# A change to a kernel

A Trainium2 kernel in raw Bass. Each change is traced through the code before it is run; then its result is given, and at the end why.

## The inputs

From the reference program:

~~~python
D_MODEL = 2048
BATCH = 1
SEQ = 256
DEPTH = 1
N_MEM = 256
NORM_EPS = 1e-6
SSD_WIDTH = D_MODEL // 2
SSD_HEAD_DIM = 64
SSD_HEADS = SSD_WIDTH // SSD_HEAD_DIM
SSD_GROUPS = 2
SSD_HEADS_PER_GROUP = SSD_HEADS // SSD_GROUPS
SSD_STATE = 128
SSD_CONV = 4
SSD_CHUNK = 128
SSD_CONV_DIM = SSD_WIDTH + 2 * SSD_GROUPS * SSD_STATE
SSD_IN = SSD_WIDTH + SSD_CONV_DIM + SSD_HEADS
RWKV_WIDTH = D_MODEL - SSD_WIDTH
RWKV_HEAD_DIM = 64
RWKV_HEADS = RWKV_WIDTH // RWKV_HEAD_DIM
RWKV_DECAY_RANK = 96
RWKV_AAA_RANK = 96
RWKV_GATE_RANK = 256
RWKV_IN = 3 * RWKV_WIDTH + RWKV_DECAY_RANK + RWKV_AAA_RANK + RWKV_GATE_RANK
RWKV_LN_EPS = 64e-5
MIX_WIDTH = SSD_WIDTH + RWKV_WIDTH
D_IN = SSD_IN + RWKV_IN
XATTN_HEADS = 4
XATTN_HEAD_DIM = D_MODEL // XATTN_HEADS
D_FF = 4 * D_MODEL
N_Q_HEADS = 16
N_KV_HEADS = 2
HEAD_DIM = 64
Q_PER_KV = N_Q_HEADS // N_KV_HEADS
WINDOW = 128
BLOCK = 128
ATTN_WIDTH = N_Q_HEADS * HEAD_DIM
KV_WIDTH = N_KV_HEADS * HEAD_DIM
SSM_GROUP = 16
def setup_inputs(seed=0):
    out = dict(first_inputs(seed))
    for name, value in second_inputs(seed + 1).items():
        if name != "x":
            out[name + "_2"] = value
    return out
def setup_inputs(seed=0):
    import zlib
    import numpy as np
    out = dict(_drawn_inputs(seed))
    spreads = {}
    factors = {'ssd_conv_b': 5.883,
     'ssd_norm_g': 4.377,
     'rwkv_w2': 6.392,
     'rwkv_a0': 3.647,
     'rwkv_k_k': 4.021,
     'rwkv_k_a': 2.707,
     'rwkv_ln_w': 7.649,
     'rwkv_ln_b': 8.0,
     'norm_x_g': 8.0,
     'norm_mem_g': 8.0,
     'norm_ffn_g': 2.973,
     'attn_norm_g_2': 6.805,
     'b_in_2': 4.392,
     'attn_sinks_2': 17.051,
     'ssm_a_re_2': 64.0,
     'ssm_a_im_2': 30.192,
     'ssm_log_dt_2': 37.48,
     'ssm_b_re_2': 41.376,
     'ssm_b_im_2': 46.216,
     'ssm_c_re_2': 42.456,
     'ssm_c_im_2': 42.584,
     'b_glu_2': 8.0,
     'ffn_norm_g_2': 3.642,
     'conv_b_2': 5.382,
     'final_norm_g_2': 7.755}
    for name, (base, spread) in spreads.items():
        noise = np.random.default_rng([zlib.crc32(name.encode()), seed]).standard_normal(out[name].shape)
        drawn = base * np.exp(spread * noise) if base else spread * noise
        out[name] = __import__('jax').numpy.asarray(drawn.astype(out[name].dtype))
    for name, factor in factors.items():
        out[name] = (out[name] * factor).astype(out[name].dtype)
    return out
~~~

## The kernel

This version passes the check below. Parts that the changes do not touch are left out, as marked.

~~~python
from contextlib import ExitStack
from dataclasses import dataclass
import numpy as np
import concourse.bass as bass
from concourse import mybir
F32 = mybir.dt.float32
F32R = mybir.dt.float32r
I32 = mybir.dt.int32
ACT = mybir.ActivationFunctionType
ALU = mybir.AluOpType
AX = mybir.AxisListType
P = 128
T = 256
D = 2048
KT = D // P
EPS = 1e-6
UNIT = 256
# ... lines 18 to 22 left out
CK = 4
RING = 4
RW = 1024 // P
# ... lines 26 to 31 left out
U_TILES = C0 + 2
# ... lines 33 to 35 left out
Q = 128
NCH = T // Q
LEVELS = 7
# ... lines 39 to 47 left out
QT = ST // 4
# ... lines 49 to 51 left out
CONST_COLS = {}
# ... lines 53 to 57 left out
def constants():
    i, j = np.arange(P)[:, None], np.arange(P)[None, :]
    lev = [((i >> (k + 1)) == (j >> (k + 1))) & (((j >> k) & 1) == 1) & (((i >> k) & 1) == 0)
# ... lines 61 to 70 left out
        self.at, self.n = {}, 0
    def add(self, name, cols):
        self.at[name] = (self.n, cols)
        self.n += cols
PARAMS = Params()
# ... lines 76 to 132 left out
def at_least(eng, s, value):
    if not (isinstance(value, int) and value < 1):
        eng.wait_ge(s, value)
# ... lines 136 to 139 left out
class Stream:
# ... lines 141 to 144 left out
        def sem(name):
            return stack.enter_context(nc.semaphore(name))
        self.x = sb("x", [P, KT, T])
        at = BASE + KT * T * 4
# ... lines 149 to 161 left out
        self.work = stack.enter_context(nc.psum_tensor("work", [P, 4, 512], F32))
# ... lines 163 to 183 left out
    def const(self, name, n=P):
        return self.consts[:, CONST_COLS[name]:CONST_COLS[name] + n]
    def par(self, name, i=None, n=1):
        at, cols = PARAMS.at[name]
# ... lines 188 to 194 left out
    def ring(self, stack, tag, parts=True, raw=None):
# ... lines 196 to 198 left out
        place = sb("raw", [P, RING, CK * UNIT])
# ... lines 200 to 239 left out
    def sp(self, eng, ph, skip=0):
# ... lines 241 to 255 left out
    def act(self, eng, phs, aside=None, emit=None, at=None, last=None, finish=True, beside=None):
        at = at or phs[-1]
# ... lines 258 to 286 left out
    def act_split(self, eng, ph, v, j, emit=None, squares=None):
# ... lines 288 to 294 left out
    def act_chunk(self, eng, ph, v, j, k):
# ... lines 296 to 300 left out
        eng.activation(self.hi[:, slot, :], self.raw[:, slot, :], ACT.Copy).then_inc(self.s_hi, 1)
# ... lines 302 to 317 left out
    def act_finish(self, eng, ph, v, s):
# ... lines 319 to 339 left out
        if kind in SPLITS:
            eng.activation(pair(ph.out, v, ph.t0)[:, :, 0, :], self.th[:, s], ACT.Copy).then_inc(done, 1)
# ... lines 342 to 352 left out
    def dve(self, eng, phs, aside=None, at=None, emit=None, last=None, finish=True, beside=None):
        at = at or phs[-1]
# ... lines 355 to 380 left out
    def split_low(self, eng, ph, v, j, k):
# ... lines 382 to 384 left out
        eng.tensor_tensor(self.lo[:, slot, :], self.raw[:, slot, :],
                          self.hi[:, slot, :].bitcast(F32), ALU.subtract).then_inc(self.s_lo, 1)
    def evacuate(self, eng, ph, v, s):
# ... lines 388 to 445 left out
        rs = self.rstd[:].unsqueeze(1).to_broadcast([P, 2, T])
        if kind == "scaled":
            eng.tensor_tensor(pair(ph.out, v, ph.t0), got, rs, ALU.mult).then_inc(self.s_free, 1)
            return
        eng.tensor_tensor(cur, got, rs, ALU.mult).then_inc(self.s_free, 1)
# ... lines 451 to 500 left out
    def pool_finish(self, eng, ph, v, s):
# ... lines 502 to 517 left out
        eng.tensor_tensor(out[:, :, 1, :], self.th[:, s], out[:, :, 0, :].bitcast(F32),
                          ALU.subtract).then_inc(self.s_pool, 1)
    def pe(self, eng, phs, beside=None):
# ... lines 521 to 528 left out
    def unit(self, eng, ph, v, j, beside=None):
# ... lines 530 to 534 left out
        for k in range(ph.nc):
# ... lines 536 to 547 left out
            for t in range(2):
                out = self.acc[:, s, t * T:(t + 1) * T]
                for q in range(CK):
# ... lines 551 to 553 left out
                    if ph.kind == "tok":
                        cols = slice(q * UNIT, (q + 1) * UNIT)
# ... lines 556 to 559 left out
                    else:
                        cols = slice(q * UNIT + t * P, q * UNIT + (t + 1) * P)
# ... lines 562 to 593 left out
    def sem(name):
        taken.append(nc.alloc_semaphore(name=name))
        return taken[-1]
# ... lines 597 to 599 left out
        self.eng, self.s, self.n = eng, s, 0
# ... lines 601 to 604 left out
def over(ap, n):
    return ap.unsqueeze(1).to_broadcast([ap.shape[0], n, ap.shape[1]])
def spread(ap, n):
    return ap.unsqueeze(2).to_broadcast([ap.shape[0], ap.shape[1], n])
def rwkv_prepare(nc, dram, s, u, b, low, lw):
    with ExitStack() as st:
        sem = semaphores(nc, st)
# ... lines 612 to 619 left out
        f1, kk, bb, kr, vt, bt, kt, sfac, xpk, zpk = (b[n] for n in (
# ... lines 621 to 623 left out
        sa, tanh = scr[:, 0:2048], scr[:, 2048:2048 + T]
# ... lines 625 to 633 left out
        cs, ex, kraw, ksq = sem("sums_ready"), sem("exps_ready"), sem("kk_raw"), sem("kk_squared")
# ... lines 635 to 641 left out
        rows = lambda hh: slice(64 * hh, 64 * hh + 64)
        def blocks(eng, c, hh, store):
            bank = (s.work, s.acc)[c][:, 2 * hh:2 * hh + 2, :].rearrange("p b n -> p (b n)")
            bank = bank.rearrange("p (g t n) -> p g t n", t=2, n=P)
            packed = dpk[:].rearrange("p (q g h t) -> p h g t q", g=8, h=2, t=2)[:, hh, 4 * c:4 * c + 4]
# ... lines 647 to 649 left out
        with nc.Block() as block:
            @block.tensor
            def _(eng):
# ... lines 653 to 697 left out
                for i, src in enumerate((bb, u[:, K0:K0 + RW, :])):
                    for j in range(RW):
                        ins = eng.transpose(s.work[:, 2 * i + j // 4, (j % 4) * P:(j % 4 + 1) * P],
                                            src[:, j, 0:Q], s.const("ident"))
                ins.then_inc(tts, 1)
            @block.scalar
            def _(eng):
# ... lines 705 to 711 left out
                eng.activation(sa, kkf, ACT.Square).then_inc(ksq, 1)
# ... lines 713 to 719 left out
                eng.wait_ge(cs, 1)
# ... lines 721 to 726 left out
                eng.activation(vts, s.work[:].rearrange("p a b -> p (a b)"), ACT.Copy).then_inc(vcp, 1)
                for c in range(NCH):
                    eng.wait_ge(scd, c + 1)
                    blocks(eng, c, 1, lambda o, i: eng.activation(o, i, ACT.Copy, scale=-1.0)).then_inc(eva, 1)
                eng.wait_ge(tts, 1)
                eng.activation(bt[:], s.work[:, 0:2, :].rearrange("p a b -> p (a b)"), ACT.Copy)
                eng.activation(kt[:], s.work[:, 2:4, :].rearrange("p a b -> p (a b)"), ACT.Copy)
            @block.vector
            def _(eng):
# ... lines 736 to 741 left out
                for i in range(2 * RW):
                    if i % 4 == 0:
                        eng.wait_ge(sg, i // 4 + 1)
                    ins = eng.tensor_tensor_scan(f1[:, i, 1:Q + 1], s.const("ones"),
                                                 decays[:, i // 2, (i % 2) * Q:(i % 2 + 1) * Q], 0.0, ALU.mult, ALU.add)
                link(ins)
                f4 = f1[:].rearrange("p (j c) q -> p j c q", c=2)
                eng.tensor_tensor(karg[:], f4[:, :, 0, Q], f4[:, :, 0, Q // 2], ALU.subtract)
                link(eng.tensor_copy(mid[:], f1[:, :, Q // 2]))
                eng.tensor_tensor(f1[:], f1[:], spread(mid[:], Q + 1), ALU.subtract)
                eng.tensor_tensor(karg[:], karg[:], mid[:].rearrange("p (j c) -> p j c", c=2)[:, :, 1],
                                  ALU.add).then_inc(cs, 1)
# ... lines 754 to 776 left out
                eng.tensor_tensor(chunks(bbf), chunks(bbf), f2[:, :, 1:Q + 1], ALU.mult)
                for c in range(NCH):
                    ins = eng.tensor_tensor(kr[:, :, c, 0, :], kk[:, :, c * Q:(c + 1) * Q], f4[:, :, c, 0:Q], ALU.mult)
# ... lines 780 to 784 left out
                eng.tensor_tensor(chunks(k), chunks(k), f2[:, :, 1:Q + 1], ALU.mult).then_inc(kht, 1)
                for c in range(NCH):
                    eng.wait_ge(scd, c + 1)
                    blocks(eng, c, 0, lambda o, i: eng.tensor_scalar(o, i, -1.0, None, ALU.mult)).then_inc(evd, 1)
                for c in range(NCH):
                    eng.tensor_tensor(kr[:, :, c, 1, :], u[:, R0:R0 + RW, c * Q:(c + 1) * Q], f4[:, :, c, 1:Q + 1],
# ... lines 791 to 794 left out
                    ins = eng.transpose(tpk[:, 496 * h:496 * h + 512], dpk[:, 512 * h:512 * h + 512])
                    link(ins)
                low_part = tpk[:].rearrange("p (k i j) -> p k i j", k=2, j=32)
                x4 = xs[:].rearrange("p (k i) c -> p k i c", k=2)
                for i in range(1, 16):
                    link(eng.tensor_tensor(tmp[:, :, 0:i, 0:i],
                                           low_part[:, :, i, 0:i].unsqueeze(2).to_broadcast([P, 2, i, i]),
                                           x4[:, :, 0:i, 0:i].rearrange("p k j c -> p k c j"), ALU.mult))
                    link(eng.tensor_reduce(x4[:, :, i, 0:i], tmp[:, :, 0:i, 0:i], AX.X, ALU.add))
                turned = dpk[:].rearrange("p (w c n) -> p w c n", w=2, n=32)
                eng.tensor_copy(turned[:, 0], xs[:].rearrange("p n c -> p c n"))
                for h in range(2):
                    ins = eng.tensor_copy(turned[:, 1, :, 16 * h:16 * h + 16], x4[:, h])
                link(ins)
                eng.transpose(xpk[:], dpk[:, 0:512])
                eng.transpose(zpk[:], dpk[:, 512:1024])
def rwkv_chunks(nc, dram, s, u, b, low, lw):
    FIRST = 4
    NL = LEVELS - FIRST
    with ExitStack() as st:
# ... lines 815 to 843 stand in the diff
                eng.dma_start(low[:], dram["g2"]).then_inc(lw, 16)
            @block.gpsimd
            def _(eng):
                for m in range(4):
# ... lines 848 to 855 stand in the diff
                            n = NL * 2 * m + 2 * (q - FIRST) + gi
# ... lines 857 to 869 stand in the diff
                for m in range(4):
                    xm = xms[m % 2]
                    mask = over(s.consts[:, CONST_COLS["upper"]:CONST_COLS["upper"] + 2 * Q], 4)
                    for n, dst, scored, masked in ((0, ab, sa, ma), (2, cr, sc, mc)):
                        for gi in range(2):
                            it = 2 * m + gi
                            eng.wait_ge(scored, it + 1)
                            at_least(eng, yr, it - 1)
                            eng.tensor_tensor(dst[:, gi].rearrange("p h a q -> p h (a q)"),
                                              banks[gi][:, n:n + 2, :].rearrange("p a (h q) -> p (a h) q", h=2),
                                              mask, ALU.mult).then_inc(masked, 1)
# ... lines 881 to 901 stand in the diff
                        for gi in range(2):
                            it = 2 * m + gi
                            eng.wait_ge(sr, it + 1)
                            for t in range(2):
                                j = 2 * (it % 4) + t
                                for hh in range(2):
                                    ins = eng.tensor_scalar(sp[rows(hh), j, hh, :],
                                                            banks[gi][rows(hh), 2, 64 * t:64 * t + 64],
                                                            sfac[rows(hh), j:j + 1], None, ALU.mult)
                            ins.then_inc(sw, 1)
            @block.scalar
            def _(eng):
                for m in range(4):
                    for q in range(FIRST, LEVELS):
# ... lines 916 to 924 stand in the diff
                                eng.activation(rh[:, gi], banks[gi][:, 0, 0:256], ACT.Copy,
                                               scale=-1.0).then_inc(rc, 1)
                    for gi in range(2):
# ... lines 928 to 934 stand in the diff
                        eng.wait_ge(yr, it + 1)
                        eng.activation(u[:, R0 + 2 * g:R0 + 2 * g + 2, c * Q:(c + 1) * Q],
                                       banks[gi][:, 1, 0:256].rearrange("p (a q) -> p a q", a=2),
                                       ACT.Copy).then_inc(yc, 1)
            @block.tensor
            def _(eng):
                def scores(m, n, src, scored):
                    toks = slice(m // 2 * Q, (m // 2 + 1) * Q)
                    for gi in range(2):
                        it = 2 * m + gi
                        bk = banks[gi]
                        if n == 0:
                            at_least(eng, yc, it - 1)
                        else:
                            at_least(eng, sw, min(it - 1, 4) + 1 if it > 1 else 0)
                        for j, hh, h in heads(it):
                            ins = eng.matmul(bk[:, n + hh, (h % 2) * 2 * Q:(h % 2 + 1) * 2 * Q], src[rows(hh), j, toks],
                                             kr[rows(hh), j, m // 2].rearrange("p a q -> p (a q)"), start=True, stop=True)
                        ins.then_inc(scored, 1)
                def products(m, gi, q):
                    it, bk, xm = 2 * m + gi, banks[gi], xms[m % 2]
                    if q < LEVELS - 1:
                        eng.wait_ge(ltr, (NL - 1) * 2 * m + 2 * (q - FIRST) + gi + 1)
                    if q == FIRST:
                        eng.wait_ge(xi, it + 1)
# ... lines 960 to 971 stand in the diff
                    it, n, bk = 2 * m + gi, NL * 2 * m + 2 * (q - FIRST) + gi, banks[gi]
                    eng.wait_ge(pc, n + 1)
                    if q == FIRST:
                        eng.wait_ge(zi, it + 1)
# ... lines 976 to 991 stand in the diff
                    for j, hh, h in sorted(heads(it)):
                        out = banks[gi][:, 0, column(h):column(h) + 64]
                        if c == 1 and hh == 0:
                            if h == 0:
                                eng.wait_ge(sw, it - 2)
                            eng.matmul(banks[gi][:, 0, column(h):column(h) + 128], kr[:, j, c, 0, :],
                                       sp[:, j].rearrange("p h n -> p (h n)"), start=True, stop=False)
                        hd = 2 * j + hh
                        ins = eng.matmul(out, cr[:, gi, h, 0, :], vt[:, c, 64 * hd:64 * hd + 64],
                                         start=c == 0, stop=c == 0 or hh == 1)
                    ins.then_inc(rr, 1)
                for m in range(4):
                    c = m // 2
                    scores(m, 0, bb, sa)
                    scores(m, 2, u[:, K0:K0 + RW, :], sc)
                    for q in range(FIRST, LEVELS - 1):
                        for gi in range(2):
                            products(m, gi, q)
                        for gi in range(2):
                            joins(m, gi, q)
                    last = LEVELS - 1
                    products(m, 0, last)
                    right_sides(m, 0)
                    products(m, 1, last)
                    joins(m, 0, last)
                    right_sides(m, 1)
                    joins(m, 1, last)
# ... lines 1019 to 1028 stand in the diff
                        eng.wait_ge(uc, it + 1)
                        for j, hh, h in heads(it):
                            hd = 2 * j + hh
                            out = banks[gi][64 * hh:64 * hh + 64, 1, (h % 2) * Q:(h % 2 + 1) * Q]
                            if c == 1:
                                eng.matmul(out, sp[:, j, hh, :], kr[:, j, c, 1, :], start=True, stop=False)
                            eng.matmul(out, us[:, gi, column(h):column(h) + 64], ab[:, gi, h, 1, :], start=c == 0, stop=False)
                            ins = eng.matmul(out, vt[:, c, 64 * hd:64 * hd + 64], cr[:, gi, h, 1, :],
                                             start=False, stop=True)
                        ins.then_inc(yr, 1)
                        if c == 0:
                            for j, hh, h in heads(it):
                                hd = 2 * j + hh
                                out = banks[gi][64 * hh:64 * hh + 64, 2, 64 * (h % 2):64 * (h % 2) + 64]
                                cols = slice(64 * hd, 64 * hd + 64)
                                eng.matmul(out, bt[:, cols], us[:, gi, column(h):column(h) + 64], start=True, stop=False)
                                ins = eng.matmul(out, kt[:, cols], vt[:, 0, cols], start=False, stop=True)
                            ins.then_inc(sr, 1)
def rwkv_output(nc, s, u, b, low, lw, wr):
    with ExitStack() as st:
        sem = semaphores(nc, st)
        g2 = low
        room = alloc(nc, st, "next_room", [P, (NEXT_RING - U_TILES * T - 2 * 1024 - 16 * (Q + 1) - 2 * RW * T)])
# ... lines 1052 to 1055 left out
        flat = lambda t: t.rearrange("p a t -> p (a t)")
        y, bonus = u[:, R0:R0 + RW, :], u[:, V0:V0 + RW, :]
        bones = s.const("half_ones")
# ... lines 1059 to 1063 left out
        cols = lambda q: slice(512 * q, 512 * q + 512)
        mixed = lambda q, part: s.a0[:, RW + 2 * q:RW + 2 * q + 2, part, :]
        with nc.Block() as block:
# ... lines 1067 to 1070 left out
            def _(eng):
# ... lines 1072 to 1078 left out
                for q in range(4):
                    eng.matmul(s.acc[:, q, :], bones, flat(y)[:, cols(q)], start=True, stop=True).then_inc(ms, 1)
                for j in range(RW):
# ... lines 1082 to 1084 left out
                    ins = eng.matmul(s.acc[0:16, 0, 0:T], s.const("sel")[:, 16 * j:16 * j + 16], kk[:, j, :],
# ... lines 1086 to 1090 left out
                for i in range(RW):
                    ins = eng.matmul(slot(s.acc, i), s.const("back", RW * P)[0:16, i * P:(i + 1) * P], inv[:],
# ... lines 1093 to 1102 left out
            def _(eng):
                eng.activation(s.eps[:, 4:5], s.eps[:, 1:2], ACT.Sqrt)
                for q in range(4):
                    eng.wait_ge(md, q + 1)
                    eng.activation(flat(kk[:])[:, cols(q)], flat(yv[:])[:, cols(q)], ACT.Square).then_inc(sq, 1)
# ... lines 1108 to 1110 left out
                for q in range(4):
                    eng.wait_ge(fin, q + 1)
                    eng.activation(mixed(q, 0), yv[:, 2 * q:2 * q + 2, :], ACT.Copy).then_inc(hi, 1)
            @block.vector
            def _(eng):
                link = Link(eng, lk)
                def low_part(q):
                    eng.wait_ge(hi, q + 1)
                    eng.tensor_tensor(mixed(q, 1), yv[:, 2 * q:2 * q + 2, :], mixed(q, 0).bitcast(F32), ALU.subtract)
                for q in range(4):
                    eng.wait_ge(ms, q + 1)
                    eng.scalar_tensor_tensor(out=flat(yv[:])[:, cols(q)], in0=s.acc[:, q, :], scalar=-1.0 / 64,
                                             in1=flat(y)[:, cols(q)], op0=ALU.mult, op1=ALU.add).then_inc(md, 1)
# ... lines 1124 to 1127 left out
                for q in range(4):
                    eng.wait_ge(vb, q + 1)
                    link(eng.tensor_tensor(flat(yv[:])[:, cols(q)], flat(yv[:])[:, cols(q)], s.acc[:, q, :], ALU.mult))
# ... lines 1131 to 1135 left out
                    eng.tensor_tensor(flat(yv[:])[:, cols(q)], flat(yv[:])[:, cols(q)], s.work[:, q, :],
# ... lines 1137 to 1141 left out
def rwkv(nc, dram, s, u, low, lw):
    wr = s.phase("w_out_r", "w_out_r", 8, 2, 2, s.a0[:, 8:16], "acc")
    with ExitStack() as st:
        b = {n: alloc(nc, st, n, shape) for n, shape in (
            ("f1", [P, 2 * RW, Q + 1]), ("kk", [P, RW, T]), ("bb", [P, RW, T]))}
# ... lines 1147 to 1154 left out
class ChunkedScan:
    LEAD = 4
    def __init__(self, nc, st, s, u, sem, wr):
# ... lines 1158 to 1172 left out
        sums = s.work[:, 0, 0:T], s.work[:, 1, 0:T]
        (dtr, lk, axr, exr, ear, dar, decs, decr, xtr, xdr, bcr, bck, str_, stc, dmr, sgr, ecr, elr, mmr, cxr,
         yr, yd, sqr, smr, inr, outr, hir, pk) = (sem(n) for n in (
# ... lines 1176 to 1181 left out
        flat = lambda t: t.rearrange("p a t -> p (a t)")
        def ssd_y(eng, it):
# ... lines 1184 to 1194 left out
            ins.then_inc(yr, 1)
# ... lines 1196 to 1200 left out
        def segment(eng, it):
# ... lines 1202 to 1214 left out
            eng.matmul(segments[gi], s.const("lower"), rhs, start=True, stop=True).then_inc(sgr, 1)
        def tensor(eng, n):
# ... lines 1217 to 1229 left out
            elif n == 2:
                eng.wait_ge(dar, 1)
                eng.matmul(s.work[:, 3, 0:NH], s.const("lower"), da[:, 0, :], start=True, stop=True).then_inc(decs, 1)
# ... lines 1233 to 1253 left out
        def scalar(eng):
# ... lines 1255 to 1260 left out
            eng.activation(flat(btok[:]), s.work[:, 2, 0:2 * P], ACT.Copy).then_inc(bck, 1)
# ... lines 1262 to 1267 left out
            eng.activation(stt[:], s.work[:, 2:4, :].rearrange("p a b -> p (a b)"), ACT.Copy).then_inc(stc, 1)
# ... lines 1269 to 1287 left out
            for g in range(2):
                eng.wait_ge(outr, 3 + g)
                eng.activation(s.a0[:, 4 * g:4 * g + 4, 0, :], ys[:, 4 * g:4 * g + 4, :], ACT.Copy).then_inc(hir, 1)
# ... lines 1291 to 1297 left out
        def vector(eng):
# ... lines 1299 to 1341 left out
            def mask(it):
# ... lines 1343 to 1352 left out
            for it in range(8):
# ... lines 1354 to 1356 left out
                eng.tensor_tensor(mm[:, gi], el[:, gi], over(cbm[:, q // 2, c, :], 4), ALU.mult).then_inc(mmr, 1)
# ... lines 1358 to 1360 left out
                eng.wait_ge(yr, it + 1)
# ... lines 1362 to 1383 left out
            for g in range(2):
# ... lines 1385 to 1387 left out
                eng.tensor_tensor(s.a0[:, h, 1, :], ys[:, h, :], s.a0[:, h, 0, :].bitcast(F32),
                                  ALU.subtract).then_inc(self.low, 1)
        self.tensor, self.scalar, self.pool, self.vector = tensor, scalar, pool, vector
class MemoryNorm:
    def __init__(self, dram, s, vx, kx, scan, sem):
        self.dram, self.s, self.scan = dram, s, scan
        self.flat = vx[:].rearrange("p a n -> p (a n)")
# ... lines 1395 to 1400 left out
    def sp(self, eng, q):
# ... lines 1402 to 1404 left out
        eng.dma_start(self.flat[:, q * n:(q + 1) * n], self.dram["mem"][:, q * n:(q + 1) * n]).then_inc(self.loaded[q], 16)
# ... lines 1406 to 1449 left out
def cross_attention(nc, s, qx, kx, vx, pe_, pt, stats, a1, sem, fo):
# ... lines 1451 to 1455 left out
    bank = lambda i: (s.work if i < 4 else s.acc)[:, i % 4, :]
    raw = qx[:].rearrange("p (r a) t -> p r (a t)", r=RING)
    with nc.Block() as block:
# ... lines 1459 to 1491 left out
        def _(eng):
# ... lines 1493 to 1496 left out
            for h in range(XH):
                eng.wait_ge(trd, h + 1)
                eng.activation(pt[:, h].rearrange("p m q -> p (m q)"), bank(h), ACT.Copy).then_inc(cpd, 1)
            for n in range(8):
                eng.wait_ge(pvd, n + 1)
                eng.activation(a1[:, 2 * n:2 * n + 2, 0, :], bank(4 + n % 4).rearrange("p (a t) -> p a t", a=2),
                               ACT.Copy).then_inc(hid, 1)
        @block.vector
        def _(eng):
# ... lines 1506 to 1514 left out
            for n in range(8):
                eng.wait_ge(hid, n + 1)
                eng.tensor_tensor(a1[:, 2 * n:2 * n + 2, 1, :], bank(4 + n % 4).rearrange("p (a t) -> p a t", a=2),
                                  a1[:, 2 * n:2 * n + 2, 0, :].bitcast(F32), ALU.subtract).then_inc(lod, 1)
# ... lines 1519 to 1536 left out
def attentions(nc, dram, s, u, wr, raw):
    with ExitStack() as st:
        sem = semaphores(nc, st)
        with ExitStack() as early:
            place = alloc(nc, early, "u_place", [P, U_TILES, T])
            scan = ChunkedScan(nc, early, s, u, sem, wr)
        a1 = alloc(nc, st, "a1", [P, KT, 2, T], F32R)
        with ExitStack() as qkv:
            qx, kx = (alloc(nc, qkv, n, [P, KT, T]) for n in ("qx", "kx"))
# ... lines 1546 to 1586 left out
            with ExitStack() as xs:
# ... lines 1588 to 1591 left out
                cross_attention(nc, s, qx, kx, vx, pe_, pt, stats, a1, semaphores(nc, xs), fo)
    return a1, fo, qx[:].rearrange("p (r a) t -> p r (a t)", r=RING)
def final_norm(nc, s, g, out_dram=None):
    with ExitStack() as st, nc.Block() as block:
        sem = semaphores(nc, st)
        sm, rt, rs, nm = (sem(g + n) for n in ("_sum", "_root", "_rstd", "_normed"))
# ... lines 1598 to 1607 left out
        def _(eng):
            eng.wait_ge(rt, 1)
            eng.reciprocal(s.rstd[:], s.root[:]).then_inc(rs, 1)
            eng.wait_ge(rs, 1)
# ... lines 1612 to 1614 left out
        if out_dram is not None:
            @block.sync
            def _(eng):
                for q in range(4):
                    eng.wait_ge(nm, 4 * q + 4)
                    eng.dma_start(out_dram[:, 1024 * q:1024 * q + 1024],
                                  s.x[:, 4 * q:4 * q + 4, :].rearrange("p a t -> p (a t)")).then_inc(rs, 16)
                eng.wait_ge(rs, 65)
# ... lines 1623 to 1638 left out
        eng.scalar_tensor_tensor(out=s.x[:, kt, :], in0=s.x[:, kt, :], scalar=s.par(g, kt), in1=self.first,
                                 op0=ALU.mult, op1=ALU.mult)
class StateTables:
    def __init__(self, nc, dram, s, stack, states, sem):
        self.dram, self.s, self.states = dram, s, states
        self.cr, self.ci, self.gr, self.gi, self.tmp = (alloc(nc, stack, "t_" + n, [P, ST, 16]) for n in (
            "cr", "ci", "gr", "gi", "tmp"))
# ... lines 1646 to 1667 left out
    def act_waves(self, eng):
# ... lines 1669 to 1671 left out
        eng.activation(self.co[:], self.rc[:], ACT.Sin).then_inc(self.waves, 1)
# ... lines 1673 to 1700 left out
    def pool_factors(self, eng):
        link, em, sqs, s = self.link, self.em, self.sqs, self.s
        tt, ts = eng.tensor_tensor, eng.tensor_scalar
        abr, abi, zr, zi, t1, den = self.abr, self.abi, self.zr, self.zi, self.t1, self.den
# ... lines 1705 to 1731 left out
    def pool_tables(self, eng, half):
# ... lines 1733 to 1735 left out
        for i in range(2):
            q = 2 * half + i
            mine = slice(QT * q, QT * q + QT)
# ... lines 1739 to 1754 left out
            for k, src in enumerate((self.gr, self.gi)):
                for b in range(QT):
                    for g in range(2):
                        rows, at = slice(64 * g, 64 * g + 64), 32 * b + 16 * g
# ... lines 1759 to 1763 left out
class WindowAttention:
    BANKS = 4
    def __init__(self, s, ua, ah, pa, tab, keys, probs, small, slp, sem):
        self.s, self.ua, self.ah, self.pa = s, ua, ah, pa
        flat = tab[:].rearrange("p a b -> p (a b)")
        self.sc = [flat[:, 2048 * g:2048 * g + 2048] for g in range(3)]
# ... lines 1770 to 1840 left out
        per = 4 // (w // P)
# ... lines 1842 to 1869 left out
    def act(self, eng, c):
        if c == 0:
            eng.wait_ge(self.vturned, 1)
            eng.activation(self.vtk.rearrange("p m d -> p (m d)"), self.s.acc[:, 3, 0:2 * P],
                           ACT.Copy).then_inc(self.vcopied, 1)
# ... lines 1875 to 1913 left out
    def copy_probs(self, eng, g, b):
# ... lines 1915 to 1918 left out
        eng.activation(self.pt[:, g % 2, 512 * b:512 * b + 512], src, ACT.Copy).then_inc(self.copied, 1)
    def output_high(self, eng, i):
        eng.wait_ge(self.summed, i + 1)
        eng.activation(self.of_output(i, 0), self.out_bank(i).rearrange("p (a q) -> p a q", a=4),
                       ACT.Copy).then_inc(self.high, 1)
# ... lines 1924 to 1967 left out
        per = 4 * P // w
# ... lines 1969 to 1976 left out
    def maxima(self, eng, g):
        n, hs, w = self.heads(g)
        cols = slice(hs[0], hs[-1] + 1)
# ... lines 1980 to 1985 left out
        eng.tensor_tensor(self.sk[:, n, cols], sinks, mxs, ALU.subtract).then_inc(self.maxed, 1)
    def inverse_sums(self, eng, g):
        n, hs, w = self.heads(g)
        cols = slice(hs[0], hs[-1] + 1)
# ... lines 1990 to 2000 left out
    def output_low(self, eng, i):
        eng.wait_ge(self.high, i + 1)
        eng.tensor_tensor(self.of_output(i, 1), self.out_bank(i).rearrange("p (a q) -> p a q", a=4),
                          self.of_output(i, 0).bitcast(F32), ALU.subtract).then_inc(self.low, 1)
class StateSpace:
    LEAD = 4
    EACH = 9
    def __init__(self, dram, s, ua, pa, gates, window, states, tab, xr, xi, bq, sem):
# ... lines 2009 to 2080 left out
    def act_last(self, eng):
# ... lines 2082 to 2087 left out
        eng.activation(s.a0[:, 0:4, 0, :], ua[:, S2:S2 + 4, :], ACT.Copy).then_inc(self.high, 1)
    def dve_last(self, eng):
# ... lines 2090 to 2092 left out
        eng.tensor_tensor(s.a0[:, 0:4, 1, :], self.ua[:, S2:S2 + 4, :], s.a0[:, 0:4, 0, :].bitcast(F32),
                          ALU.subtract).then_inc(self.low, 1)
    def output(self, eng, q):
        eng.wait_ge(self.summed, q + 1)
        eng.scalar_tensor_tensor(out=self.ua[:, S2 + q, :], in0=self.ua[:, S2 + q, :], scalar=self.s.par("d2", q),
                                 in1=self.ybank(q), op0=ALU.mult, op1=ALU.add).then_inc(self.mixed, 1)
    def dve(self, eng, previous):
# ... lines 2100 to 2105 left out
        def one():
# ... lines 2107 to 2114 left out
        def split():
            calls[0] += 1
            while done[0] < min(chunks, self.LEAD + 4 * self.EACH * calls[0] // 64):
                one()
        for _ in range(self.LEAD):
            one()
        for q in range(4):
            er, ei = (self.tab[:, q % 2, S5_E + k * QT * T:S5_E + (k + 1) * QT * T].rearrange("p (a t) -> p a t", a=QT)
                      for k in range(2))
            xr, xi = self.xrs[q % 2], self.xis[q % 2]
            eng.wait_ge(self.tables_in[q % 2], 16 * (q // 2 + 1))
            for p in range(2):
# ... lines 2127 to 2130 left out
                pr = slice(2 * p, 2 * p + 2)
# ... lines 2132 to 2138 left out
                tt(q2, ei[:, pr], re, ALU.mult).then_inc(self.bu_read, 1)
# ... lines 2140 to 2168 left out
def feed_forwards(nc, dram, s, a1, fo, raw, out_dram, states):
    with ExitStack() as st:
        sem = semaphores(nc, st)
# ... lines 2172 to 2196 left out
        xr = reals[:, 0], reals[:, 1]
        xi = ub[:, 2 * KT - QT:2 * KT, :], ua[:, Q2:Q2 + QT, :]
# ... lines 2199 to 2206 left out
        window = WindowAttention(s, ua, ah, pa, tab, xr[0], ub[:, KT:2 * KT, :], small, slp, sem)
        space = StateSpace(dram, s, ua, pa, ps, window, states, tab, xr, xi, bq, sem)
# ... lines 2209 to 2321 left out
def alloc(nc, stack, name, shape, dt=F32):
    return stack.enter_context(nc.sbuf_tensor(name, shape, dt))
# ... lines 2324 to 2327 left out
def mixers(nc, dram, s, s_load, s_prm, s_const, s_zero):
    with ExitStack() as st:
# ... lines 2330 to 2332 left out
        with ExitStack() as rg:
# ... lines 2334 to 2345 left out
            with nc.Block() as block:
                @block.sync
                def _(eng):
                    n = KT * T // 4
                    flat = s.x[:].rearrange("p a b -> p (a b)")
                    eng.dma_start(s.prm[:], dram["prm"]).then_inc(s_prm, 16)
                    for c in range(RING):
                        eng.dma_start(flat[:, c * n:(c + 1) * n], dram["x"][:, c * n:(c + 1) * n]).then_inc(s_load[c], 16)
# ... lines 2354 to 2377 left out
def tiled(a):
    rows, cols = a.shape
# ... lines 2380 to 2387 left out
def lay_out(i):
# ... lines 2389 to 2392 left out
    def cols(a, b):
# ... lines 2394 to 2404 left out
    def rows(v):
        return np.broadcast_to(v[None, :], (P, v.shape[0]))
# ... lines 2407 to 2426 left out
    packed = np.concatenate([prm[n] for n in PARAMS.at], axis=1)
# ... lines 2428 to 2454 left out
    for part, a in enumerate((re, im)):
# ... lines 2456 to 2472 left out
~~~

## The check

Each version is built for the chip and then run in the instruction-level simulator with its race detector on. The run must end, and the outputs must be finite and agree with the reference within bounds. A version can fail by a data race, a semaphore race, a deadlock, NaN or inf, wrong values, a read of memory that it has not written, or a refusal by the build. The simulator fills memory that was never written with NaN and refuses most reads of bytes that still belong to an earlier tile.

## Change 1, to the kernel above

~~~diff
--- before.py
+++ after.py
@@ -815,29 +815,35 @@
         sem = semaphores(nc, st)
         ab = alloc(nc, st, "ab", [P, 2, 4, 2, Q])
         cr = alloc(nc, st, "cr", [P, 2, 4, 2, Q])
-        xm0, zm, pm, lt = (alloc(nc, st, n, [P, 2, 4, Q]) for n in ("xm", "zm", "pm", "lt"))
+        zm = alloc(nc, st, "zm", [P, 2, 4, Q])
+        xm0, xm1, pm, lt = (alloc(nc, st, n, [P, 2, 4, Q // 2]) for n in ("xm", "xm_next", "pm", "lt"))
         rh, us = (alloc(nc, st, n, [P, 2, 256]) for n in ("rh", "us"))
         flat = b["f1"][:].rearrange("p a q -> p (a q)")
         sp = flat[:, 0:RW * P].rearrange("p (j h n) -> p j h n", h=2, n=64)
-        xms = xm0[:], flat[:, RW * P:2 * RW * P].rearrange("p (g h q) -> p g h q", g=2, h=4)
+        xms = xm0, xm1
         bb, kr, vt, bt, kt, sfac, xpk, zpk = (b[n] for n in ("bb", "kr", "vt", "bt", "kt", "sfac", "xpk", "zpk"))
         banks = (s.work, s.acc)
-        (sa, sc, ma, mc, xi, xr, zi, zr, ltr, pr, pc, qr, rr, rc, ur, uc, yr, yc, sr, sw) = (sem(n) for n in (
+        (sa, sc, ma, mc, xi, xr, zi, zr, ltr, pr, pc, qx, qz, rr, rc, ur, uc, yr, yc, sr, sw) = (sem(n) for n in (
             "ab_scored", "cr_scored", "ab_masked", "cr_masked", "x_started", "x_ready", "z_started", "z_ready",
-            "l_ready", "lx_ready", "lx_copied", "xlx_ready", "rhs_ready", "rhs_copied", "u_ready", "u_copied",
+            "l_ready", "lx_ready", "lx_copied", "xlx_ready", "zlx_ready", "rhs_ready", "rhs_copied", "u_ready", "u_copied",
             "y_ready", "y_copied", "state_sum", "state_ready"))
-        tops = lambda name: over(s.const(name), 4)
+        own = lambda name, p: over(s.const(name)[rows(p), rows(p)], 4)
+        diagonal = ((0, 0), (2, 1), (2, 0), (0, 1), (1, 0), (3, 1), (3, 0), (1, 1))
+        place = lambda h, n, at: (n + h // 2, slice(at + 64 * (h % 2), at + 64 * (h % 2) + 64))
+        side = lambda q: 2 * ((q - FIRST) % 2)
+        paired = lambda bk, n, at: bk[:, n:n + 2, at:at + Q].rearrange("p a (h q) -> p a h q", h=2)
+        quad = lambda t: t.rearrange("p (a h) q -> p a h q", a=2)
         rows = lambda hh: slice(64 * hh, 64 * hh + 64)
         heads = lambda it: [(2 * (it % 4) + h % 2, h // 2, h) for h in range(4)]
         column = lambda h: 64 * (2 * (h % 2) + h // 2)
-        def block_diagonal(packed, it):
+        def block_diagonal(eng, out, packed, it):
             mine = packed[:].rearrange("p (c h) -> p h c", h=32)[:, 4 * it:4 * it + 4]
-            return (mine.unsqueeze(2).to_broadcast([P, 4, 8, 16]),
-                    over(s.const("blocks"), 4).rearrange("p h (b c) -> p h b c", c=16))
-        split = lambda t: t.rearrange("p h (b c) -> p h b c", c=16)
+            for p in range(2):
+                ins = eng.tensor_tensor(out[rows(p)].rearrange("p h (b c) -> p h b c", c=16),
+                                        mine[rows(p)].unsqueeze(2).to_broadcast([64, 4, 4, 16]),
+                                        own("blocks", p).rearrange("p h (b c) -> p h b c", c=16), ALU.mult)
+            return ins
         top, end = slice(0, Q // 2), slice(Q // 2, Q)
-        upper, lower = (top, end), (end, top)
-        four = lambda bk, i: bk[:, i, :].rearrange("p (h q) -> p h q", h=4)
         with nc.Block() as block:
             @block.sync
             def _(eng):
@@ -848,8 +854,7 @@
                     for gi in range(2):
                         it = 2 * m + gi
                         at_least(eng, ur, it - 1)
-                        one, mask = block_diagonal(zpk, it)
-                        eng.tensor_tensor(split(zm[:, gi]), one, mask, ALU.mult).then_inc(zi, 1)
+                        block_diagonal(eng, zm[:, gi, :, top], zpk, it).then_inc(zi, 1)
                     for q in range(FIRST, LEVELS - 1):
                         for gi in range(2):
                             it = 2 * m + gi
@@ -857,13 +862,15 @@
                             if q == FIRST:
                                 eng.wait_ge(ma, it + 1)
                             at_least(eng, pr, n - 1)
-                            eng.tensor_tensor(lt[:, gi], ab[:, gi, :, 0, :], tops(f"lev{q}"), ALU.mult).then_inc(ltr, 1)
+                            for p in range(2):
+                                ins = eng.tensor_tensor(lt[rows(p), gi], ab[rows(p), gi, :, 0, rows(p)],
+                                                        own(f"lev{q}", p), ALU.mult)
+                            ins.then_inc(ltr, 1)
             @block.vector
             def _(eng):
                 def start_x(m):
                     for gi in range(2):
-                        one, mask = block_diagonal(xpk, 2 * m + gi)
-                        eng.tensor_tensor(split(xms[m % 2][:, gi]), one, mask, ALU.mult).then_inc(xi, 1)
+                        block_diagonal(eng, xms[m % 2][:, gi], xpk, 2 * m + gi).then_inc(xi, 1)
                 eng.memset(sp, 0.0).then_inc(sw, 1)
                 start_x(0)
                 eng.wait_ge(sw, 1)
@@ -881,21 +888,24 @@
                     for q in range(FIRST, LEVELS):
                         for gi in range(2):
                             bk = banks[gi]
-                            eng.wait_ge(qr, NL * 2 * m + 2 * (q - FIRST) + gi + 1)
+                            n = NL * 2 * m + 2 * (q - FIRST) + gi
                             if q == FIRST:
                                 eng.wait_ge(xi, 2 * m + gi + 1)
                                 eng.wait_ge(zi, 2 * m + gi + 1)
                             else:
                                 eng.wait_ge(xr, (NL - 1) * 2 * m + 2 * (q - 1 - FIRST) + gi + 1)
-                                eng.wait_ge(zr, NL * 2 * m + 2 * (q - 1 - FIRST) + gi + 1)
+                                eng.wait_ge(zr, n - 1)
                             if q < LEVELS - 1:
-                                eng.tensor_tensor(xm[:, gi], xm[:, gi], bk[:, 2, :].rearrange("p (h q) -> p h q", h=4),
+                                eng.wait_ge(qx, (NL - 1) * 2 * m + 2 * (q - FIRST) + gi + 1)
+                                eng.tensor_tensor(quad(xm[:, gi]), quad(xm[:, gi]), paired(bk, 2 - side(q), 0),
                                                   ALU.subtract).then_inc(xr, 1)
-                                part = (slice(0, P), slice(0, Q))
+                                eng.wait_ge(qz, n + 1)
+                                eng.tensor_tensor(quad(zm[:, gi, :, top]), quad(zm[:, gi, :, top]), paired(bk, side(q), Q),
+                                                  ALU.subtract).then_inc(zr, 1)
                             else:
-                                part = upper
-                            eng.tensor_tensor(zm[part[0], gi, :, part[1]], zm[part[0], gi, :, part[1]],
-                                              four(bk, 3)[part[0], :, part[1]], ALU.subtract).then_inc(zr, 1)
+                                eng.wait_ge(qz, n + 1)
+                                eng.tensor_scalar(zm[top, gi, :, end], bk[top, 3, 0:256].rearrange("p (h q) -> p h q", h=4),
+                                                  -1.0, None, ALU.mult).then_inc(zr, 1)
                         if q == FIRST and m < 3:
                             start_x(m + 1)
                     if m < 2:
@@ -916,9 +926,12 @@
                         for gi in range(2):
                             it, n = 2 * m + gi, NL * 2 * m + 2 * (q - FIRST) + gi
                             eng.wait_ge(pr, n + 1)
-                            at_least(eng, qr, n - 1)
-                            rs, cs = lower if q == LEVELS - 1 else (slice(0, P), slice(0, Q))
-                            eng.activation(pm[rs, gi, :, cs], four(banks[gi], 1)[rs, :, cs], ACT.Copy).then_inc(pc, 1)
+                            at_least(eng, qz, n - 1)
+                            if q < LEVELS - 1:
+                                eng.activation(quad(pm[:, gi]), paired(banks[gi], side(q), 0), ACT.Copy).then_inc(pc, 1)
+                            else:
+                                eng.activation(pm[end, gi], banks[gi][end, 1, 0:256].rearrange("p (h q) -> p h q", h=4),
+                                               ACT.Copy).then_inc(pc, 1)
                             if q == LEVELS - 1:
                                 eng.wait_ge(rr, it + 1)
                                 at_least(eng, ur, it - 1)
@@ -928,7 +941,8 @@
                         it = 2 * m + gi
                         eng.wait_ge(ur, it + 1)
                         at_least(eng, yr, it - 1)
-                        eng.activation(us[:, gi], banks[gi][:, 0, 256:512], ACT.Copy).then_inc(uc, 1)
+                        eng.activation(us[:, gi].rearrange("p (h a n) -> p a h n", a=2, h=2), paired(banks[gi], 0, 256),
+                                       ACT.Copy).then_inc(uc, 1)
                     for gi in range(2):
                         it = 2 * m + gi
                         c, g = it // 4, it % 4
@@ -960,12 +974,14 @@
                         eng.wait_ge(ma, it + 1)
                     else:
                         eng.wait_ge(xr, (NL - 1) * 2 * m + 2 * (q - 1 - FIRST) + gi + 1)
-                    for h in range(4):
-                        if q < LEVELS - 1:
-                            ins = eng.matmul(bk[:, 1, h * Q:(h + 1) * Q], lt[:, gi, h, :], xm[:, gi, h, :],
+                    if q < LEVELS - 1:
+                        for h, p in diagonal:
+                            n, cols = place(h, side(q), 0)
+                            ins = eng.matmul(bk[rows(p), n, cols], lt[rows(p), gi, h, :], xm[rows(p), gi, h, :],
                                              start=True, stop=True)
-                        else:
-                            ins = eng.matmul(four(bk, 1)[end, h, top], ab[top, gi, h, 0, end], xm[top, gi, h, top],
+                    else:
+                        for h in range(4):
+                            ins = eng.matmul(bk[end, 1, 64 * h:64 * h + 64], ab[top, gi, h, 0, end], xm[top, gi, h, :],
                                              start=True, stop=True)
                     ins.then_inc(pr, 1)
                 def joins(m, gi, q):
@@ -976,16 +992,21 @@
                         eng.wait_ge(mc, it + 1)
                     else:
                         eng.wait_ge(zr, NL * 2 * m + 2 * (q - 1 - FIRST) + gi + 1)
-                    for h in range(4):
-                        if q < LEVELS - 1:
-                            eng.matmul(bk[:, 2, h * Q:(h + 1) * Q], zm[:, gi, h, :], pm[:, gi, h, :],
-                                       start=True, stop=True)
-                            ins = eng.matmul(bk[:, 3, h * Q:(h + 1) * Q], pm[:, gi, h, :], zm[:, gi, h, :],
+                    if q < LEVELS - 1:
+                        for h, p in diagonal:
+                            n, cols = place(h, 2 - side(q), 0)
+                            ins = eng.matmul(bk[rows(p), n, cols], zm[rows(p), gi, h, top], pm[rows(p), gi, h, :],
                                              start=True, stop=True)
-                        else:
-                            ins = eng.matmul(four(bk, 3)[top, h, end], pm[end, gi, h, top], zm[end, gi, h, end],
+                        ins.then_inc(qx, 1)
+                        for h, p in diagonal:
+                            n, cols = place(h, side(q), Q)
+                            ins = eng.matmul(bk[rows(p), n, cols], pm[rows(p), gi, h, :], zm[rows(p), gi, h, top],
                                              start=True, stop=True)
-                    ins.then_inc(qr, 1)
+                    else:
+                        for h in range(4):
+                            ins = eng.matmul(bk[top, 3, 64 * h:64 * h + 64], pm[end, gi, h, :], zm[end, gi, h, top],
+                                             start=True, stop=True)
+                    ins.then_inc(qz, 1)
                 def right_sides(m, gi):
                     it, c = 2 * m + gi, m // 2
                     eng.wait_ge(mc, it + 1)
@@ -1019,10 +1040,16 @@
                     for gi in range(2):
                         it = 2 * m + gi
                         eng.wait_ge(rc, it + 1)
+                        for h in (0, 2, 1, 3):
+                            n, cols = place(h, 0, 256)
+                            eng.matmul(banks[gi][top, n, cols], zm[top, gi, h, top], rh[top, gi, column(h):column(h) + 64],
+                                       start=True, stop=True)
                         eng.wait_ge(zr, NL * 2 * m + 2 * (NL - 1) + gi + 1)
-                        for h in range(4):
-                            ins = eng.matmul(banks[gi][:, 0, 256 + column(h):320 + column(h)], zm[:, gi, h, :],
-                                             rh[:, gi, column(h):column(h) + 64], start=True, stop=True)
+                        for h0 in range(2):
+                            for h, p in ((h0, 1), (h0 + 2, 1), (h0, 0), (h0 + 2, 0)):
+                                n, cols = place(h, 0, 256)
+                                ins = eng.matmul(banks[gi][end, n, cols], zm[rows(p), gi, h, (end, top)[p]],
+                                                 rh[rows(p), gi, column(h):column(h) + 64], start=p == 1, stop=p == 0)
                         ins.then_inc(ur, 1)
                     for gi in range(2):
                         it = 2 * m + gi
~~~

### Trace

1. Hunks in order.
- Allocations: `zm` keeps [P,2,4,128]; `xm0`, `xm1`, `pm`, `lt` become [P,2,4,64]; `xms` leaves `f1`. `qr` splits into `qx`, `qz`. New helpers `own`, `diagonal`, `place`, `side`, `paired`, `quad`; `block_diagonal` issues two 64-partition instructions.
- GpSimd: `zm[:, gi, :, top]` start; `lt` in two halves.
- Vector: `start_x`; the `xm`/`zm` updates with new waits and banks; last level written by `tensor_scalar`.
- Scalar: `pm` copy, `us` copy.
- Tensor: `products`, `joins`, and the u matmuls, now 64-row tiles.

2. Space. Old: four tiles of 4096 B per partition = 16384 B. New: 4096 + 4×2048 = 12288 B. One semaphore more. `own` names `rows` before its definition, but is called only later.

3. Counts. NL = 3, levels q = 4, 5, 6. `qz` rises once per `joins`: 6 per m, order n = 6m + 2(q−4) + gi, as `qr` did; Vector waits n+1, up to 24. `qx` rises for q = 4, 5: 4 per m; the wait 4m + 2(q−4) + gi + 1 gives 1, 2, 3, 4 for m=0 and ends at 16. `zr ≥ n−1` equals the old 6m + 2(q−5) + gi + 1. In `joins`, `ins.then_inc(qx)` and `ins.then_inc(qz)` sit on different matmuls. Every wait can be met.

4. Bank map per set `bk`. side(4)=0, side(5)=2.
- q=4: products banks 0,1 cols 0:128; X join banks 2,3 cols 0:128; Z join banks 0,1 cols 128:256.
- q=5: products 2,3; X join 0,1; Z join 2,3 cols 128:256.
- q=6: products bank 1, partitions 64:128; join bank 3, partitions 0:64.

The Trainium skill, "PSUM — Partial Sum Buffer", states that two engines in one bank × quadrant collide even on disjoint columns, so each pair below is tested by bank.

5. Scores against q=4. `products` waits `ma ≥ it+1`, which frees banks 0,1 from Vector's mask read. `joins` waits `mc ≥ it+1` before writing 2,3, and `pc ≥ n+1` before the Z join enters 0,1, which Scalar has just read. Vector reads 2,3 after `qx` while TensorE writes 0,1: disjoint.

6. q=5. `products` writes 2,3 after `xr` of q=4, the last reader there. Vector may still read 0,1 for the Z update; the X join into 0,1 waits `zr` of q=4 and `pc`. Scalar's read of 2,3 follows `pr`, and the Z join follows `pc`. Ordered.

7. q=6. `products(m,0,6)` writes bank 1 after `xr` of q=5, the read of 0,1. `right_sides` writes bank 0; it follows `products` in TensorE's program, behind that `xr` wait. The join into bank 3 waits `zr` of q=5, the read of 2,3. Scalar reads bank 1 while TensorE writes bank 0, and the other gi uses the other tensor.

8. u matmuls. The first four write banks 0,1, partitions 0:64, cols 256:384, after `rc ≥ it+1` and before the `zr` wait. `rc` follows Scalar's read of bank 0; the bank 1 read (`pc`) was awaited in `joins`. They read `zm[top, gi, h, top]`, last written at q=5, awaited in `joins(m,gi,6)`. Vector meanwhile writes `zm[top, gi, :, end]`, other columns, and reads bank 3. No overlap. Scalar's `us` read of 0,1 waits `ur`; y writes bank 1 after `uc`. The next scores wait `yc`, which follows `uc` on Scalar.

9. Row tiles into one bank. The same page warns that two TensorE writes from different row tiles of one tiling mode into one bank × quadrant collide, and that different row tiles cannot use one bank at once. In `diagonal`, banks alternate: (0,0)→n, (2,1)→n+1, (2,0)→n+1, (0,1)→n. The pair (2,1),(2,0) is adjacent in bank n+1 from row tiles 64 and 0, but writes partitions 64:128 and 0:64, different quadrants, which the measured collision does not include. The broader per-bank wording does cover it, so this remains a risk.

10. The bottom half of u, h0=0:
- (0,1): bank 0, rows 64, start;
- (2,1): bank 1, rows 64, start;
- (0,0): bank 0, rows 0, accumulate;
- (2,0): bank 1, rows 0, accumulate.

All write partitions 64:128. For h0=1, (1,1) returns to bank 0 from row tile 64. So (0,1) and (0,0) write the same bytes of bank 0, same quadrants, from different row tiles, with one matmul to bank 1 between and no wait. Does the gap order them? The Trainium skill, "TensorE: Matmul & The Clock Gate", states that matmuls start and end in program order but that distinct row groups run concurrently, about 4 ns apart. (2,1) shares the row group of (0,1), so it cannot overlap it in the array, and (0,0) starts after (2,1). That argues for separation of the streaming, yet it is no semaphore; whether the drain of (0,1) has ended, the Trainium skill does not say. The suspicion stays open.

11. Accumulate bits. Each bank has one open group at a time: start at (0,1), add at (0,0), then the next start at (1,1). The bank 1 start touches only bank 1. The top-half groups lie in other quadrants and are single matmuls.

12. Values and written bytes. `out = lhsT.T @ rhs`. Old `zm` held top-left, bottom-right and upper blocks. Bottom of u = zm[top,end]ᵀ·rh[top] + zm_br ᵀ·rh[end]. `(end, top)[p]` gives `top` for p=1 (compact bottom-right block) and `end` for p=0: correct. `zm[end,…,end]` is never written and never read. The upper block was zero before level 6, since the earlier masks act within 64-blocks, so 0 − product equals the −1.0 multiply. `place` puts h at bank h//2, offset 64(h%2), and `paired`/`quad` read a = h//2, inner h%2. `us` column for h is 64(2(h%2) + h//2); the view "(h a n)" gives (h%2)·128 + a·64, the same. `block_diagonal` broadcasts 16 values over 4 blocks, masked by the 64×64 diagonal of `blocks`.

13. Operands and overwrites. `own(p)` starts at partition 64p like the data, so two SBUF inputs share a quadrant. GpSimd touches no PSUM. lhsT and rhs start at the same partition in every matmul. GpSimd's `zm` rewrite waits `ur ≥ it−1`, which follows that gi's last `zr`. Only the second of two instructions increments `zi`, `ltr`, `xi`; the PSUM page gives those queues as strict FIFO, and each Q7 core handles its own partitions, so completion of the first half on GpSimd rests on the idle cores' in-order response. `start_x(m+1)` overwrites the buffer read in m−1, behind `qz` waits of m. `pm` rewrite waits `qz ≥ n−1`.

14. Weighing. Counts, values and cross-engine bank use close. The riskiest new access is the accumulate of step 10 into `banks[gi][end, n, cols]` from two row tiles; what separates them is the order `((h0, 1), (h0 + 2, 1), (h0, 0), (h0 + 2, 0))`, which always places a matmul to the other bank between row-tile changes within one bank × quadrant. No fault is certain. A bank conflict there would be met first; a pass is the somewhat likelier forecast.

Verdict before the run: it passes the check (chance of passing: 60 in 100).

### Result

The version failed with a data race.

~~~text
PsumBankConflict: PSUM bank conflict (core 0): PE WRITE(work) and the earlier PE WRITE(work) both use PSUM bank 4, partitions 64-95, and nothing orders them: the earlier instruction is PE instruction #2561 and engine PE is only synchronized with PE instructions through #2548. PSUM collision: two Tensor Engine matmuls from different row tiles (stationary operands at SBUF partitions 64 and 0, tiling mode 64x64) write the same PSUM bank quadrant (partitions 64-127 and 64-127) without ordering. The PE array runs different row tiles of one tiling mode concurrently; on trn2 this is NRT error 1004 (PSUM_COLLISION) at 4 or more fp32 columns per matmul and silently wrong sums at 1-2 columns.
Prior Instruction I-3411 :  PE Matmult wait:S[z_ready]>=5 out=[dt.float32@work_set+131328:[[2048, 64], [1, 64]]] in=[dt.float32@rh_set+32768:[[512, 64], [1, 64]], dt.float32@zm_set+65536:[[1024, 64], [1, 64]]] start_tensor_calc=True stop_tensor_calc=False tile_size=(64, 64) tile_position=(64, 64) 
Current Instruction I-3413 :  PE Matmult out=[dt.float32@work_set+131328:[[2048, 64], [1, 64]]] in=[dt.float32@rh_set:[[512, 64], [1, 64]], dt.float32@zm_set+64:[[1024, 64], [1, 64]]] start_tensor_calc=False stop_tensor_calc=True tile_size=(64, 64) tile_position=(0, 64) 
~~~

## Trying a fix

Step 10 left this fault open. I-3411 is its (0,1) start from row tile 64 and I-3413 its (0,0) accumulate from row tile 0, both on `work` partitions 64-127, with nothing awaited between. One contraction over all 128 rows needs no such ordering.

~~~diff
--- before.py
+++ after.py
@@ -905,4 +905,5 @@
                             else:
                                 eng.wait_ge(qz, n + 1)
+                                eng.tensor_copy(zm[end, gi, :, end], zm[end, gi, :, top])
                                 eng.tensor_scalar(zm[top, gi, :, end], bk[top, 3, 0:256].rearrange("p (h q) -> p h q", h=4),
                                                   -1.0, None, ALU.mult).then_inc(zr, 1)
@@ -1046,9 +1047,8 @@
                                        start=True, stop=True)
                         eng.wait_ge(zr, NL * 2 * m + 2 * (NL - 1) + gi + 1)
-                        for h0 in range(2):
-                            for h, p in ((h0, 1), (h0 + 2, 1), (h0, 0), (h0 + 2, 0)):
-                                n, cols = place(h, 0, 256)
-                                ins = eng.matmul(banks[gi][end, n, cols], zm[rows(p), gi, h, (end, top)[p]],
-                                                 rh[rows(p), gi, column(h):column(h) + 64], start=p == 1, stop=p == 0)
+                        for h in (0, 2, 1, 3):
+                            n, cols = place(h, 0, 256)
+                            ins = eng.matmul(banks[gi][end, n, cols], zm[:, gi, h, end],
+                                             rh[:, gi, column(h):column(h) + 64], start=True, stop=True)
                         ins.then_inc(ur, 1)
                     for gi in range(2):
~~~

The bottom half becomes one matmul per head over 128 rows, so no two row tiles write its bank quadrant. The copy fills `zm[end, gi, :, end]` after the `zr` wait of level 5, and the following `tensor_scalar` carries the `zr` increment on the same queue; counts and space are unchanged. The new risk is that copy's ordering, and a later fault hidden by the early stop. `diagonal` ties each row tile to its own partitions, so a pass is likely. Chance of passing: 82 in 100.

The patched version passed the check.

The pass confirms that one 128-row matmul per head removes the race, so the patch cures the fault; its copy was not tested alone, nor the patched version on a chip. "no two row tiles write its bank quadrant" holds only for this stretch: bank 1's partitions 64:128 also take products from row tile 64, then 0, kept apart by `xr`. The 64-row bottom half is given up; semaphore waits wherever the row tile changes within one bank quadrant, also inside each accumulation group, could have kept it.

## Why change 1 failed

The rule stands in the Trainium skill, "PSUM — Partial Sum Buffer": two row tiles of one tiling mode writing one bank × quadrant need software ordering, which queue order does not give. Before the change one matmul per head contracted all 128 rows of this product, so the product had no second row tile.

A chip could be harmed too (not run): that page reports error 1004 at 4 or more fp32 columns, and each of these matmuls writes 64. Whether the matmul between them keeps the two writes apart on a chip is not shown.

The trace in hindsight. Step 10 found the pair and ended "The suspicion stays open"; step 14 then forecast a pass, naming as protection an order that "always places a matmul to the other bank between row-tile changes". Step 9 had already cited the rule that such writes collide, and the printed loop has no `wait_ge` between the two. An unordered pair under a stated rule should have decided the forecast.

Step 10's claim that (2,1) "cannot overlap" (0,1) is also unsound: the TensorE page says that one matmul's drain overlaps the next one's fill.

Step 13 lets GpSimd's completion rest on idle cores, each core handling "its own partitions". The Q7 cores are counted from the operand's start partition, so the same cores serve both 64-partition halves, one after the other.

Step 9's "banks alternate" is false of its own list, in which (2,1) and (2,0) follow each other in bank n+1; (0,1) and (1,0) do so in bank n. Its risk, adjacent `diagonal` matmuls in one bank on different quadrants, remains in the patched version. The simulator pass does not settle it for a chip, where the quoted vendor wording is per bank.

To carry over. When a change splits a 128-row contraction into 64-row matmuls, list for each PSUM bank × quadrant the start partitions of the stationary operands of the matmuls writing it. Two different row tiles of one tiling mode there need an order by a wait or an explicit drain, unless they are given different banks or merged into a single full-row matmul; interleaving a matmul to another bank orders nothing.
